# A change to a kernel

A Trainium2 kernel in raw Bass. Each change is traced through the code before it is run; then its result is given, and at the end why.

## The inputs

From the reference program:

~~~python
D_MODEL = 1024
BATCH = 1
SEQ = 256
DEPTH = 1
MIX_WIDTH = D_MODEL
SGU_GROUPS = 4
SGU_CH = D_MODEL // 8
SGU_WIDTH = SGU_GROUPS * SGU_CH
CHUNK = 128
DIFF_HEADS = 4
DIFF_QK_DIM = D_MODEL // 16
DIFF_V_DIM = 2 * DIFF_QK_DIM
DIFF_QK_WIDTH = DIFF_HEADS * 2 * DIFF_QK_DIM
DIFF_WIDTH = DIFF_HEADS * DIFF_V_DIM
Q_BLOCK = 128
IN_WIDTH = 2 * SGU_WIDTH + 2 * DIFF_QK_WIDTH + DIFF_WIDTH
MEM_LEN = 256
MEM_HEADS = 4
MEM_HEAD_DIM = D_MODEL // MEM_HEADS
MEM_WIDTH = MEM_HEADS * MEM_HEAD_DIM
N_GROUPS = 4
EXPERTS_PER_GROUP = 8
N_EXPERTS = N_GROUPS * EXPERTS_PER_GROUP
TOP_K = 2
D_EXPERT = D_MODEL // 2
EXPERT_BLOCK = 128
RMS_EPS = 1e-6
LN_EPS = 1e-5
N_MIXERS = 2
ATT_HEADS = 8
ATT_HEAD_DIM = D_MODEL // ATT_HEADS
MOBA_BLOCK = 256
MOBA_TOPK = 3
MOBA_QUERY_CHUNK = 32
MLSTM_HEADS = 8
MLSTM_DV = D_MODEL // MLSTM_HEADS
MLSTM_DQK = MLSTM_DV // 2
MLSTM_CHUNK = 64
GATE_SOFTCAP = 15.0
D_FF = 4 * D_MODEL
N_ATTN_LAYERS = (DEPTH + N_MIXERS - 1) // N_MIXERS
def setup_inputs(seed=0):
    out = dict(first_inputs(seed))
    for name, value in second_inputs(seed + 1).items():
        if name != "x":
            out[name + "_2"] = value
    return out
def setup_inputs(seed=0):
    import zlib
    import numpy as np
    out = dict(_drawn_inputs(seed))
    spreads = {}
    factors = {'sgu_ln_b': 3.914,
     'lambda_k1': 4.558,
     'lambda_q2': 4.616,
     'norm_xq': 2.844,
     'norm_mem': 3.618,
     'b_router_group': 50.016,
     'b_router_expert': 30.916,
     'norm_ffn': 3.055}
    for name, (base, spread) in spreads.items():
        noise = np.random.default_rng([zlib.crc32(name.encode()), seed]).standard_normal(out[name].shape)
        drawn = base * np.exp(spread * noise) if base else spread * noise
        out[name] = __import__('jax').numpy.asarray(drawn.astype(out[name].dtype))
    for name, factor in factors.items():
        out[name] = (out[name] * factor).astype(out[name].dtype)
    return out
~~~

## The kernel

This version passes the check below. Parts that the changes do not touch are left out, as marked.

~~~python
import math
import concourse.bass as bass
from concourse import mybir
F32 = mybir.dt.float32
I32 = mybir.dt.int32
F32R = mybir.dt.float32r
BF16 = mybir.dt.bfloat16
ALU = mybir.AluOpType
ACT = mybir.ActivationFunctionType
AX = mybir.AxisListType.X
P = 128
PIECE = 4096
UNIT = PIECE // 2
# ... lines 14 to 16 left out
TILE = 8192
# ... lines 18 to 22 left out
class Count:
    def __init__(self, nc, name, order, after=None):
        self.sem = after.sem if after else nc.alloc_semaphore(name)
        self.made = after.total if after else 0
        self.value = {key: self.made + n for n, key in enumerate(order, 1)}
        self.total = self.made + len(self.value)
    def at(self, key):
        return self.sem, self.value[key]
    def inc(self, key):
        self.made += 1
        assert self.value[key] == self.made, key
        return self.sem, 1
# ... lines 35 to 38 left out
    def inc(self):
        self.made += 1
        return self.sem, 1
# ... lines 42 to 44 left out
    def __init__(self, nc, plan, after=None):
        turn, kept, self.bank = list(range(8)), {}, {}
# ... lines 47 to 62 left out
    def freed(self, name):
        return self.free[self.bank[name]].at(name)
    def inc(self, name):
        return self.free[self.bank[name]].sem, 1
# ... lines 67 to 72 left out
    def inc(self, name):
        if name not in self.sems:
            self.sems[name] = self.nc.alloc_semaphore("load_" + name)
        return self.sems[name], 16
# ... lines 77 to 86 left out
    def at(self, name, experts):
        return self.sems[name], experts + self.AHEAD
    def inc(self, name):
        return self.sems[name], 1
FIRST_UNITS = {
# ... lines 92 to 104 left out
SECOND_UNITS = {
# ... lines 106 to 140 left out
def build_program(nc, a, out):
    _, S, D = a["x"].shape
    NH = S // P
    KC = D // P
# ... lines 145 to 151 left out
    NE = a["b_router_expert"].shape[1]
# ... lines 153 to 158 left out
    HALF = KC // 2
    JT = P // SLOTS
# ... lines 161 to 163 left out
    PE, DVE, SC, POOL, SP = nc.tensor, nc.vector, nc.scalar, nc.gpsimd, nc.sync
    at = -(-nc.sbuf_base // 32) * 32
    ring = nc.alloc_sbuf_tensor("ring", [P, RING * PIECE], F32)
    extra = nc.alloc_sbuf_tensor("extra_piece", [P, PIECE], F32)
    arena = [nc.alloc_sbuf_tensor(f"arena{i}", [P, 2048], F32) for i in range(7)]
# ... lines 169 to 181 left out
    iota = nc.alloc_sbuf_tensor("iota", [P, P], F32)
# ... lines 183 to 188 left out
    banks = [nc.alloc_psum_tensor(f"bank{i}", [P, 512], F32) for i in range(8)]
# ... lines 190 to 193 left out
    X, XN, XT = tok(arena[0]), tok(arena[1]), chunks(arena[2])
# ... lines 195 to 201 left out
    def weight_parts(name, *offsets):
        return [[rounded(f"{name}_{part}{i}", UNIT, offsets[i] + k * TILE)
# ... lines 204 to 206 left out
    parts1.append([rounded("w1_high2", UNIT, arena_at + 4 * TILE), rounded("w1_low2", UNIT, LOW1)])
    parts1.append([rounded(f"w1_{part}3", UNIT, extra_at + k * TILE) for k, part in enumerate(("high", "low"))])
    lanes2, parts2 = pieces(2, 3, 4, 5), weight_parts("w2", slot_at(6), slot_at(6) + 2 * TILE)
    parts2.append([rounded(f"w2_{part}2", UNIT, slot_at(0) + k * TILE) for k, part in enumerate(("high", "low"))])
    order1, order2 = list(FIRST_UNITS), list(SECOND_UNITS)
    dense1, dense2 = a["dense_first"], a["dense_second"]
    w_experts = a["w_experts"]
    def buffers(order, alone, three_from=None):
        of, before, held, turn, turns = {}, {}, {}, 0, (0, 1)
        for u in order:
# ... lines 217 to 220 left out
            of[u], before[u], held[b] = b, alone.get(u, held.get(b)), u
        return of, before
    buffer1, buffer2 = buffers(order1, {"om3": "qm3"}, "km0"), buffers(order2, {"o3": None})
    def place_words(place, n=1):
        return places[:, place * UNIT:(place + n) * UNIT]
    EXPERT_ORDER = [(n - j // 4, j) for n in range(NE + 1) for j in range(6) if 0 <= n - j // 4 < NE]
    def expert_words(h, n):
        block, part = divmod(h + (6 if h >= len(EXPERT_ORDER) - 2 else 2 if h >= 4 else 0), 6)
        return w_experts[block][:, part * UNIT:(part + n) * UNIT]
    loads = Loads(nc)
    lane1_sem = [nc.alloc_semaphore(f"first_lane{i}") for i in range(len(lanes1))]
    lane2_sem = [nc.alloc_semaphore(f"second_lane{i}") for i in range(len(lanes2))]
    place_sem = [nc.alloc_semaphore(f"expert_place{i}") for i in range(PLACES)]
    by_rows = [n for u in order1 for n in ([f"{u}{c}" for c in range(3)] if u[0:2] == "v." else []) + [u]]
# ... lines 235 to 245 stand in the diff
    early2 = Count(nc, "first_tokens0_then_second_tokens0", [u for u in order2 if u[0] in "voy"], early1)
    bank1 = Banks(nc, FIRST_BANKS)
    consts = Count(nc, "constants", ("zero", "ones", "half", "ident", "dist", "alibi", "iota", "tri1", "tri", "tie0", "tie", "router"))
    squares = Count(nc, "squares", ("h0", "h1", "mem0", "mem1", "xq0", "xq1", "ffn0", "ffn1", "zr0", "zr1", "z0", "z1", "pre0", "pre1"))
    meansq = Count(nc, "mean_square", ("h0", "h1", "mem0", "mem1", "sgu", "o0", "o1", "xq0", "xq1", "ffn0", "ffn1",
                                       "p0", "p1", "a0", "a1", "pre0", "pre1", "y0", "y1"))
    rstd = Count(nc, "rstd", ("h0", "h1", "mem0", "mem1", "sgu", "o0", "o1", "xq0", "xq1", "ffn0", "ffn1", "p0", "z0", "p1",
                              "z1", "a0", "a1", "pre0", "pre1", "y0", "y1"))
    mem_low_done = Count(nc, "memory_low_then_squared_low", ("all",))
    rows_v = Count(nc, "scaled_rows_v", ("xq0", "xq1"))
    rows_s = Count(nc, "scaled_rows_s", ("xq0", "xq1", "ffn0", "ffn1", "x0", "x1"))
    turned = Count(nc, "turned", ["rh", "rm", "sguw", "oT0", "oT1"] + [f"{t}{h}{c}" for t in ("xqT", "fT", "pT") for h in range(2) for c in range(2)] + ["r1"]
                   + [f"eT{h}{c}" for h in range(2) for c in range(2)] + ["r2"])
    norm_wide = Count(nc, "norm_wide", ("h0", "h1", "mem0", "mem1", "r10", "r11", "r20", "r21"))
# ... lines 260 to 267 stand in the diff
    exped = Count(nc, "exped", [u for u in heads if u[0] != "m"])
    softened = Count(nc, "softened", heads)
    probs_turned = Count(nc, "probs_turned", heads)
    applied = Count(nc, "applied", heads)
# ... lines 272 to 286 left out
    rows_low_done = Count(nc, "rows_low", (0, "1 first half", 1))
# ... lines 288 to 292 left out
    G_MIX, G_XQ, G_MEM, G_FFN, G_PRE2, G_FFN2 = range(6)
# ... lines 294 to 311 left out
    xqT = [chunks(rounded("xqT_high", 2048, arena_at + 4 * TILE)), chunks(rounded("xqT_low", 2048, LOW1))]
# ... lines 313 to 377 left out
        PE.matmul(o, lh, rh, start=start, stop=False, skip_group_check=True)
        PE.matmul(o, lh, rl, start=False, stop=False, skip_group_check=True)
        return PE.matmul(o, ll, rh, start=False, stop=stop, skip_group_check=True)
    def features(u, plan, split, unit, parts, buffer, x, ready=(), pairs=slice(0, 2 * KC)):
        PE.wait_ge(*split.at(u))
        w = [t[:, :].rearrange("p (c n) -> p c n", c=KC) for t in parts[buffer[0][u]]]
        bank = open_bank(plan, u) if pairs.start == 0 else banks[plan.bank[u]]
# ... lines 385 to 387 left out
        for n, k in order[pairs]:
            if ready and n == 0 and k % HALF == 0:
                for name in ready[k // HALF]:
                    PE.wait_ge(*plan.freed(name))
# ... lines 392 to 395 left out
    def rows(u, plan, split, unit, early, parts, buffer, x, into, first_row, n_rows, closing, ready=None,
             halves=(0, 1), row_ready=None, closed=None, between=None):
# ... lines 398 to 400 left out
        for h in halves:
            if ready:
                PE.wait_ge(*ready[h])
            for j, name in enumerate(into[h]):
                for c in range(n_rows):
                    f = first_row + c
                    if row_ready and h == halves[0]:
                        PE.wait_ge(*row_ready[c])
                    last = three(banks[plan.bank[name]][:, :], [t[:, f, h * P:(h + 1) * P] for t in x],
                                 [t[:, c, 512 * j:512 * (j + 1)] for t in w], f == 0, closing and c == n_rows - 1)
                    if between and j == 0 and c < n_rows - 1:
                        between(c)
                if closed and closing and j == 0:
                    last.then_inc(*closed.inc(name))
                if between and j == 0:
                    between(n_rows - 1)
            last.then_inc(*(early.inc(u) if h == 0 else unit.inc(u)))
    def turn(plan, tag, ready, count_tag=None, src=XN, halves=(0, 1)):
        s = src.rearrange("t h (c p) -> t h c p", p=P)
        for h in halves:
            for r in ready[h]:
                PE.wait_ge(*r)
            for c4 in range(2):
                bank = open_bank(plan, f"{tag}{h}{c4}")
                for c in range(4):
                    last = PE.transpose(bank[:, c * P:(c + 1) * P], s[:, h, 4 * c4 + c, :], ident[:, :])
                last.then_inc(*turned.inc(f"{count_tag or tag}{h}{c4}"))
    def round_high(u, order, lanes, lane_sem, parts, buffer, high, unit):
        n = order.index(u)
        turn = n // len(lanes) + (0 if order is order1 and n % len(lanes) < 2 else 1)
        SC.wait_ge(lane_sem[n % len(lanes)], 16 * turn)
        if buffer[1][u]:
            SC.wait_ge(*unit.at(buffer[1][u]))
        SC.activation(parts[buffer[0][u]][0][:, :], lanes[n % len(lanes)], ACT.Copy).then_inc(*high.inc(u))
    def evacuate(plan, name, dst, scale=1.0, func=None):
        SC.activation(dst, banks[plan.bank[name]][:, :], func or ACT.Copy, scale=scale).then_inc(*plan.inc(name))
    def evacuate_part(plan, name, dst):
        SC.activation(dst, banks[plan.bank[name]][:, 0:dst.shape[1]], ACT.Copy).then_inc(*plan.inc(name))
    def turned_highs(plan, tag, h, dst, gain, count_tag=None, groups=(0, 1)):
        for c4 in groups:
            name = f"{count_tag or tag}{h}{c4}"
            SC.wait_ge(*turned.at(name))
            for c in range(4):
                k = 4 * c4 + c
# ... lines 445 to 450 stand in the diff
    def scale_half(tag, h, dst, src):
        SC.wait_ge(*rstd.at(f"{tag}{h}"))
        SC.activation(dst[:, h, 512:1024], src[:, h, 512:1024], ACT.Copy, scale=stat(tag, h)).then_inc(*rows_s.inc(f"{tag}{h}"))
    def take_low(u, order, lanes, parts, buffer, high, split):
        n = order.index(u)
# ... lines 456 to 475 stand in the diff
        DVE.tensor_scalar(r, r, RMS_EPS, None, ALU.add).then_inc(*meansq.inc(name))
        DVE.wait_ge(*rstd.at(name))
        DVE.tensor_scalar(dst[:, h, 0:512], src[:, h, 0:512], r, None, ALU.mult).then_inc(*rows_v.inc(name))
    def rsqrt(name, s):
        POOL.wait_ge(*meansq.at(name))
        POOL.tensor_tensor(s, s, minus_half[:, 0:s.shape[1]], ALU.pow).then_inc(*rstd.inc(name))
    def load_first(u):
        n = order1.index(u)
# ... lines 484 to 486 left out
    def load_head(first, n):
        o = slice(KC + first * HEAD if first else 0, KC + (first + n) * HEAD)
        SP.dma_start(head[:, o], a["head"][:, o]).then_inc(*loads.inc(f"head{first}"))
    def load_row(name, src):
        SP.dma_start(bc[:, :], src.partition_broadcast(P).rearrange("q l n -> q (l n)")).then_inc(*loads.inc(name))
    def first_sync():
# ... lines 493 to 497 left out
        for h in range(NH):
            SP.dma_start(X[:, h, :], a["x"][0, h * P:(h + 1) * P, :]).then_inc(*loads.inc(f"x{h}"))
# ... lines 500 to 505 left out
        for half, name in enumerate(("sgu_ln_g", "sgu_ln_b")):
            SP.dma_start(bc[:, 512 * half:512 * (half + 1)],
# ... lines 508 to 540 left out
    def first_gpsimd():
        POOL.memset(ident[:, :], 0.0).then_inc(*consts.inc("zero"))
        POOL.memset(ones[:, :], 1.0).then_inc(*consts.inc("ones"))
        POOL.memset(minus_half, -0.5).then_inc(*consts.inc("half"))
# ... lines 545 to 588 left out
    def first_tensor():
        def f(u, x, ready=(), pairs=slice(0, 2 * KC)):
            features(u, bank1, split1, unit1, parts1, buffer1, x, ready, pairs)
        def r(u, x, into, first_row, n_rows, closing, ready=None, halves=(0, 1)):
            rows(u, bank1, split1, unit1, early1, parts1, buffer1, x, into, first_row, n_rows, closing, ready, halves)
        def out_rows(tag, x, unit, ready=None, halves=(0, 1)):
# ... lines 595 to 659 left out
        def token_turn(h):
            s = X.rearrange("t h (c p) -> t h c p", p=P)
            for c4 in range(2):
                PE.wait_ge(*bank1.freed(f"om.{h}.{c4}"))
# ... lines 664 to 666 left out
                last.then_inc(*turned.inc(f"fT{h}{c4}"))
        def logits_of(h):
            bank = open_bank(bank1, f"logits{h}")
            for k in range(KC):
                if k % HALF == 0:
                    PE.wait_ge(*bank1.freed(f"fT{h}{k // HALF}"))
# ... lines 673 to 688 left out
        def mem_apply(h):
            pT = scratch(h).rearrange("p (k q) -> p k q", q=S)
# ... lines 691 to 714 left out
        bank = open_bank(bank1, "rh")
# ... lines 716 to 722 left out
        bank = open_bank(bank1, "rm")
# ... lines 724 to 728 left out
        bank = open_bank(bank1, "sguw")
# ... lines 730 to 780 left out
        for half in range(2):
# ... lines 782 to 822 left out
        bank = open_bank(bank1, "ranks")
# ... lines 824 to 831 left out
    def first_scalar():
        def high(u):
            round_high(u, order1, lanes1, lane1_sem, parts1, buffer1, high1, unit1)
# ... lines 835 to 837 left out
        def rows_high(u, c):
            o = slice(512 * c, 512 * (c + 1))
            done = high1.inc(f"{u}{c}" if c < 3 else u)
            SC.activation(parts1[buffer1[0][u]][0][:, o], w_raw[:, HALF * (u == "v.1") + c, :], ACT.Copy).then_inc(*done)
        def column_highs(tag, high, raw, gain, chunks_):
            for c in chunks_:
                SC.activation(high[:, c, :], raw[:, c, :], ACT.Copy, scale=gain[:, c:c + 1]).then_inc(*t_high.inc(f"{tag}{c}"))
        def feature_out(u, dst, scale=1.0, func=None):
# ... lines 846 to 857 left out
        def diff_turn_out(u):
            qb = u % NH
            SC.wait_ge(*probs_turned.at(f"d{u}"))
            SC.activation(scratch(u)[:, 256:256 + (qb + 1) * P], banks[bank1.bank[f"t{u}"]][:, 0:(qb + 1) * P],
                          ACT.Copy).then_inc(*bank1.inc(f"t{u}"))
        def o_copy(qb):
            SC.wait_ge(*applied.at(f"d{6 + qb}"))
            SC.activation(o_sb[qb].rearrange("p h n -> p (h n)"), banks[bank1.bank[f"O{qb}"]][:, :],
                          ACT.Copy).then_inc(*o_copied.inc(qb))
# ... lines 867 to 878 left out
        def mem_out(h):
            SC.wait_ge(*applied.at(f"m{h}"))
            SC.activation(flat(omT[0][:, 2 * h:2 * h + 2, :]), banks[bank1.bank[f"mo{h}"]][:, :],
                          ACT.Copy).then_inc(*head_high.inc(f"m{h}"))
# ... lines 883 to 909 left out
        SC.activation(bias_high, sgu_bias, ACT.Copy).then_inc(*bias_split.inc("high"))
# ... lines 911 to 928 left out
        for n in range(NH):
            SC.wait_ge(*bank1.freed(f"g{n}"))
            SC.activation(mixedT[0][:, 0:4, n * P:(n + 1) * P], gated[n], ACT.Copy).then_inc(*sgu_high.inc(n))
# ... lines 932 to 1002 left out
        SC.dma_start(wr, a["w_router"].rearrange("p (c n) -> p c n", c=KC)).then_inc(*loads.inc("router"))
# ... lines 1004 to 1013 left out
        def token_chunks(h):
            SC.wait_ge(*turned.at(f"fT{h}1"))
            SC.activation(XT[:, 4:8, h * P:(h + 1) * P],
                          banks[bank1.bank[f"fT{h}1"]][:, :].rearrange("p (c t) -> p c t", c=4),
                          ACT.Copy).then_inc(*bank1.inc(f"fT{h}1"))
# ... lines 1019 to 1033 left out
        SC.activation(ones16, ones[:, :], ACT.Copy).then_inc(*rank_parts.inc("ones"))
        SC.activation(tri16, tri, ACT.Copy).then_inc(*rank_parts.inc("tri"))
# ... lines 1036 to 1038 left out
    def first_vector():
        def low(u):
            take_low(u, order1, lanes1, parts1, buffer1, high1, split1)
        def features_out(u, dst, scale, norms="rh", row_=row_h):
# ... lines 1043 to 1049 left out
        def column_lows(tag, parts, raw, gain, chunks_):
            for c in chunks_:
                DVE.wait_ge(*t_high.at(f"{tag}{c}"))
# ... lines 1053 to 1055 left out
        def rows_low(u, c):
# ... lines 1057 to 1060 left out
            DVE.tensor_tensor(p[1][:, o], w_raw[:, HALF * (u == "v.1") + c, :], p[0][:, o].bitcast(F32),
                              ALU.subtract).then_inc(*done)
# ... lines 1063 to 1128 left out
        def mem_low(h):
            DVE.wait_ge(*head_high.at(f"m{h}"))
            c = slice(2 * h, 2 * h + 2)
            DVE.tensor_tensor(flat(omT[1][:, c, :]), banks[bank1.bank[f"mo{h}"]][:, :],
                              flat(omT[0][:, c, :]).bitcast(F32), ALU.subtract).then_inc(*bank1.inc(f"mo{h}"))
# ... lines 1134 to 1139 left out
        def token_chunks(h):
            DVE.wait_ge(*turned.at(f"fT{h}0"))
            DVE.tensor_scalar(XT[:, 0:4, h * P:(h + 1) * P],
                              banks[bank1.bank[f"fT{h}0"]][:, :].rearrange("p (c t) -> p c t", c=4), 1.0, None,
                              ALU.mult).then_inc(*bank1.inc(f"fT{h}0"))
# ... lines 1145 to 1148 left out
        def token_rows_low(h):
            high, low = rows_high_low
            DVE.wait_ge(*rows_s.at(f"ffn{h}"))
            for o in (slice(0, D // (1 + h)), slice(D // 2, D))[:1 + h]:
                DVE.scalar_tensor_tensor(out=low[:, h, o], in0=X[:, h, o], scalar=stat("ffn", h),
                                         in1=high[:, h, o].bitcast(F32), op0=ALU.mult,
                                         op1=ALU.subtract).then_inc(*rows_low_done.inc("1 first half" if h and o.start == 0 else h))
# ... lines 1156 to 1190 left out
        DVE.tensor_tensor(bias_low, sgu_bias, bias_high.bitcast(F32), ALU.subtract).then_inc(*bias_split.inc("low"))
# ... lines 1192 to 1199 left out
        DVE.tensor_tensor(lam[:, 0:1], lam[:, 3:4], lam[:, 2:3], ALU.subtract).then_inc(*lam_done.inc("minus"))
# ... lines 1201 to 1223 left out
        for n in range(NH):
            DVE.wait_ge(*sgu_high.at(n))
            o = slice(n * P, (n + 1) * P)
            DVE.tensor_tensor(mixedT[1][:, 0:4, o], gated[n], mixedT[0][:, 0:4, o].bitcast(F32),
                              ALU.subtract).then_inc(*mixed.inc(n))
# ... lines 1229 to 1255 left out
        for qb in range(NH):
# ... lines 1257 to 1262 left out
            DVE.scalar_tensor_tensor(
                out=mixedT[1][:, 4:8, o], in0=banks[bank1.bank[f"oT{qb}"]][:, :].rearrange("p (h t) -> p h t", t=P),
                scalar=small[:, 1:2], in1=mixedT[0][:, 4:8, o].bitcast(F32), op0=ALU.mult,
                op1=ALU.subtract).then_inc(*bank1.inc(f"oT{qb}"))
# ... lines 1267 to 1314 left out
    def choose_experts(h):
        DVE.wait_ge(*logits_mm.at(f"logits{h}"))
        DVE.wait_ge(*rstd.at(f"ffn{h}"))
        DVE.scalar_tensor_tensor(out=logits[:, h, :], in0=banks[bank1.bank[f"logits{h}"]][:, 0:NR], scalar=stat("ffn", h),
                                 in1=rb, op0=ALU.mult, op1=ALU.add).then_inc(*bank1.inc(f"logits{h}"))
        DVE.wait_ge(*bank1.freed(f"logits{h}"))
        one, other = [P, NG, EPG, EPG], [P, NG, NG]
        DVE.tensor_tensor(ahead_e, le[:, h, :, :].unsqueeze(3).to_broadcast(one), le[:, h, :, :].unsqueeze(2).to_broadcast(one),
                          ALU.subtract).then_inc(*own_v.inc())
        apart_e = own_v.last()
        DVE.tensor_tensor(ahead_g, lg[:, h, :].unsqueeze(2).to_broadcast(other), lg[:, h, :].unsqueeze(1).to_broadcast(other),
                          ALU.subtract).then_inc(*own_v.inc())
# ... lines 1327 to 1343 left out
        DVE.scalar_tensor_tensor(out=assigned[:, h, :].rearrange("p (g e) -> p g e", g=NG), in0=wins_e[:, h, :, :],
                                 scalar=EPG - 2.5, in1=hot_g[:, h, :].unsqueeze(2).to_broadcast([P, NG, EPG]), op0=ALU.is_gt,
                                 op1=ALU.mult).then_inc(*done)
    def lead_of_choice():
# ... lines 1348 to 1353 left out
        DVE.tensor_tensor(eg, lg, top.to_broadcast([P, NH, NG]), ALU.subtract).then_inc(*chosen.inc("top"))
# ... lines 1355 to 1359 left out
        DVE.tensor_tensor(apart, m2, m1, ALU.subtract).then_inc(*own_v.inc())
# ... lines 1361 to 1370 left out
        DVE.scalar_tensor_tensor(out=place, in0=ranks[:, 0:2 * NE].rearrange("p (h n) -> p h n", h=NH), scalar=1.0,
                                 in1=assigned, op0=ALU.add, op1=ALU.mult).then_inc(*own_v.inc())
# ... lines 1373 to 1417 left out
    SP_IOTA = arena[5][:, 1792:1792 + P]
# ... lines 1419 to 1439 left out
    def gather(q, four, p, bank, width=FOUR * SLOTS):
# ... lines 1441 to 1478 left out
    def down_half(q, n, words, odd, half, signal, into=None, ht=None):
# ... lines 1480 to 1492 left out
    def scatter(q, y_made, turned_, b, h, signal, mark=None, second_half_made=None):
# ... lines 1494 to 1503 left out
        if signal:
            last.then_inc(*q.inc("scattered"))
# ... lines 1506 to 1519 left out
    def hiddenT_out(q, n, into=None):
# ... lines 1521 to 1523 left out
        SC.activation((HT if into is None else into)[:, 0:HCH * P], MISC[:, 256:256 + HCH * P], ACT.Copy).then_inc(*q.inc("hiddenT"))
    def y_high_out(q, n, b, odd, turned_, scattered, halves_done=None, bank=None):
        SC.wait_ge(*q.at("down", n + 1))
        SC.wait_ge(*q.at("scattered", scattered))
# ... lines 1528 to 1541 left out
    def build_route(q, e, b, turned_):
        DVE.wait_ge(*q.at("turned", turned_))
        first = iota[:, :].rearrange("p (j s) -> p j s", j=JT)
# ... lines 1545 to 1551 left out
    def build_lone_route(q, e, turned_):
        DVE.wait_ge(*q.at("turned", turned_))
        first = SP_IOTA.rearrange("p (j s) -> p j s", j=JT)
# ... lines 1555 to 1559 left out
    def xT_odd_out(q, four, p, layout, bank, gate_up_read, experts=FOUR):
# ... lines 1561 to 1567 left out
    def routeT_out(q, turn_, b, o, scattered, bank):
        DVE.wait_ge(*q.at("turned", turn_ + 1))
        DVE.wait_ge(*q.at("scattered", scattered))
# ... lines 1571 to 1606 left out
    def landed(h):
        begun = max(first for first, _ in EXPERT_LOADS if first <= h)
        return place_sem[begun % PLACES], 16 * sum(first % PLACES == begun % PLACES for first, _ in EXPERT_LOADS if first <= h)
# ... lines 1610 to 1658 left out
        four, before = n // FOUR, (n - 1) // 2
# ... lines 1660 to 1685 left out
    def tensor_begin():
# ... lines 1687 to 1702 left out
        PE.wait_ge(*rows_low_done.at("1 first half"))
# ... lines 1704 to 1751 left out
    last_rows_high, last_rows_low = nc.alloc_semaphore("last_rows_high"), nc.alloc_semaphore("last_rows_low")
    LAST_HT = arena[5][:, 512:1024]
    tensor_step(NE - 1)
    scalar_step(NE - 1)
# ... lines 1756 to 1763 stand in the diff
        if n >= len(lanes2):
            SP.wait_ge(*split2.at(order2[n - len(lanes2)]))
        SP.dma_start(lanes2[n % len(lanes2)], dense2[n]).then_inc(lane2_sem[n % len(lanes2)], 16)
    for i, u in enumerate(order2[0:8]):
# ... lines 1768 to 1773 left out
    for engine in engines:
# ... lines 1775 to 1826 left out
    with nc.If(spill > 0):
        scatter(q, NE, NE, LAST % 3, 0, False)
        scatter(q, NE, NE, LAST % 3, 1, False, last_pair_scattered)
        for engine in engines:
# ... lines 1831 to 1845 left out
        for engine in engines:
            engine.wait_ge(*sq.at("scattered", passes * NE))
# ... lines 1848 to 1851 left out
    tokens0_scattered = nc.alloc_semaphore("tokens0_scattered")
    scatter(q, NE, NE, LAST % 3, 0, False, tokens0_scattered, (last_rows_low, 1))
    scatter(q, NE, NE, LAST % 3, 1, True)
    bank2 = Banks(nc, SECOND_BANKS, bank1)
    x_span2 = rounded("xT_low_high", (arena_at + 2 * TILE - slot_at(8) - TILE) // 4 + 2048, slot_at(8) + TILE)
    xT2 = [chunks(x_span2[:, x_span2.shape[1] - 2048:]), chunks(x_span2[:, 0:2048])]
# ... lines 1858 to 1873 left out
    added = Count(nc, "mixed_sgu_then_added", [f"{t}{h}{j}" for t in ("a", "y") for h in range(NH) for j in range(2)], mixed)
    stored = nc.alloc_semaphore("stored")
    def second_sync():
        load_second(order2[8])
        SP.wait_ge(*z_gained.at(1))
# ... lines 1879 to 1881 left out
        SP.wait_ge(*added.at("a11"))
        load_row("ffn_post", a["norm_ffn_post_2"])
        for u in order2[25:]:
            load_second(u)
        for h in range(NH):
            for j in range(2):
                o = slice(512 * j, 512 * (j + 1))
                SP.wait_ge(*added.at(f"y{h}{j}"))
                SP.dma_start(out[0, h * P:(h + 1) * P, o], X[:, h, o]).then_inc(stored, 16)
        SP.wait_ge(stored, 16 * NH * 2)
    def second_gpsimd():
# ... lines 1893 to 1897 left out
        rsqrt("a1", small[:, 18:19])
# ... lines 1899 to 1902 left out
    def second_tensor():
        def f(u, x):
            features(u, bank2, split2, unit2, parts2, buffer2, x)
        def wide_features(u):
            PE.wait_ge(*split2.at(u))
            w_high, w_low = [t[:, :].rearrange("p (c n) -> p c n", c=KC) for t in parts2[buffer2[0][u]]]
            into = [open_bank(bank2, f"{u}.{n}") for n in range(2)]
            for n in range(2):
                for k in range(KC):
                    o = slice(n * P, (n + 1) * P)
                    PE.matmul(into[n][:, :].rearrange("p (l t) -> p l t", t=S), w_high[:, k, o], x_low_high[k],
                              start=k == 0, stop=False, skip_group_check=True)
# ... lines 1915 to 1921 stand in the diff
                for n in range(2):
                    open_bank(bank2, f"{u}.{n}")
            into = [banks[bank2.bank[f"{u}.{n}"]] for n in range(2)]
            tokens = slice(h * P, (h + 1) * P)
            for c4 in range(2):
                for n in range(2):
                    for k in range(c4 * HALF, (c4 + 1) * HALF):
                        if n == 0:
                            PE.wait_ge(*ready[k])
                        o = slice(n * P, (n + 1) * P)
                        PE.matmul(into[n][:, :].rearrange("p (l t) -> p l t", t=S)[:, :, tokens], w_high[:, k, o],
# ... lines 1933 to 1938 stand in the diff
            rows(u, bank2, split2, unit2, early2, parts2, buffer2, x, into, first_row, n_rows, closing, ready, halves,
                 row_ready, closed, between)
        def out_rows(tag, x, unit, of, halves=(0, 1), between=None):
            into = [[f"{tag}.{h}.{j}" for j in range(2)] for h in range(NH)]
            if unit == 0:
                for h in halves:
                    for j in range(2):
                        open_bank(bank2, f"{tag}.{h}.{j}")
            r(f"{tag}{unit}", x, into, 2 * unit, 2, unit == of - 1, halves=halves, closed=closed2, between=between)
# ... lines 1948 to 1964 left out
        def own_apply(h):
            pT = scratch(h)
# ... lines 1967 to 1971 left out
            hd = slice(h * DH2, (h + 1) * DH2)
            PE.matmul(bank[:, 0:S], v2[:, 0, hd], pT[:, 0:S], start=True, stop=False)
            PE.matmul(bank[:, P:S], v2[:, 1, hd], pT[:, S:S + P], start=False, stop=True).then_inc(*applied.inc(f"a{h}"))
# ... lines 1975 to 1977 left out
        def turn_sum(tag, h, src, ready, count_tag, groups=(0, 1)):
            for c4 in groups:
                PE.wait_ge(*ready[c4])
                bank = open_bank(bank2, f"{tag}{h}{c4}")
                for c in range(4):
                    o = (4 * c4 + c) * P
                    last = PE.transpose(bank[:, c * P:(c + 1) * P], src[:, h, o:o + P], ident[:, :])
                last.then_inc(*turned.inc(f"{count_tag}{h}{c4}"))
        def turn_norms(r):
            bank = open_bank(bank2, r)
            for h in range(NH):
# ... lines 1989 to 2003 stand in the diff
        f("q1", xT2)
        own_scores(0)
        own_scores(1)
        f("k1", xT2)
        f("q2", xT2)
# ... lines 2009 to 2012 left out
        f("k2", xT2)
        own_apply(0)
        own_apply(1)
        f("q3", xT2)
# ... lines 2017 to 2020 left out
        f("k3", xT2)
# ... lines 2022 to 2024 left out
        r("v1.0", xT2, [["v1.0"], ["v1.1"]], 0, 4, False)
# ... lines 2026 to 2029 left out
        r("v1.1", xT2, [["v1.0"], ["v1.1"]], 4, 4, True)
        PE.wait_ge(*bank2.freed("a1"))
# ... lines 2032 to 2042 left out
        out_rows("o", o_parts, 2, 4, (0,))
        PE.wait_ge(*bank2.freed("a6"))
        PE.wait_ge(*bank2.freed("a7"))
        out_rows("o", o_parts, 3, 4, (0,))
# ... lines 2047 to 2054 stand in the diff
            if i:
                wide_features(f"f{i}")
            if i == 1:
                turn_norms("r2")
# ... lines 2059 to 2061 left out
    def second_scalar():
        def high(u):
            round_high(u, order2, lanes2, lane2_sem, parts2, buffer2, high2, unit2)
# ... lines 2065 to 2070 left out
        def z_copy(b):
            evacuate(bank1, f"acc{b}", XN[:, b // 2, 512 * (b % 2):512 * (b % 2 + 1)])
        def z_squares(name, h, src, dump, s):
            square_sum(src[:, h, :], tok(dump)[:, h, :], f"{name}{h}", s)
        def norm_row(r):
            SC.wait_ge(*turned.at(r))
            SC.activation(row[r], banks[bank2.bank[r]][:, 0:S], ACT.Copy).then_inc(*bank2.inc(r))
# ... lines 2078 to 2086 left out
        def own_turn_out(h):
            SC.wait_ge(*probs_turned.at(f"a{h}"))
            SC.activation(scratch(h)[:, 0:3 * P], banks[bank2.bank[f"t{h}"]][:, 0:3 * P], ACT.Copy).then_inc(*bank2.inc(f"t{h}"))
        def own_out(h):
            SC.wait_ge(*applied.at(f"a{h}"))
            SC.activation(o_parts[0][:, h, :], banks[bank2.bank[f"a{h}"]][:, 0:S], ACT.Copy).then_inc(*head_high.inc(f"a{h}"))
        def small_sum(i):
            if i >= 2:
                SC.wait_ge(*sq_high.at(i - 2))
            SC.wait_ge(*unit2.at(f"f{i}"))
            for n in range(2):
                last = SC.activation(scratch(2 * (i % 2))[:, n * S:(n + 1) * S], banks[bank2.bank[f"f{i}.{n}"]][:, 0:S],
                                     ACT.Copy)
            last.then_inc(*small_sums.inc(i))
        def squared_high(i):
            kept, square = scratch(2 * (i % 2)), scratch(2 * (i % 2) + 1)
            SC.wait_ge(*kept_rows.at(i))
            if i >= 2:
# ... lines 2105 to 2117 stand in the diff
            z_squares("zr", h, XN, arena[3], small[:, 16 + 2 * h:17 + 2 * h])
        high("q0")
        SC.wait_ge(*z_gained.at(0))
        z_squares("z", 0, X, arena[4], small[:, 20:21])
        SC.wait_ge(*z_gained.at(1))
        z_squares("z", 1, X, arena[4], small[:, 21:22])
        high("k0")
        for h in range(NH):
            SC.wait_ge(*rstd.at(f"z{h}"))
            SC.wait_ge(*squares.at(f"z{h}"))
            SC.activation(X[:, h, :], X[:, h, :], ACT.Copy, scale=small[:, 16 + 2 * h:17 + 2 * h]).then_inc(*rows_s.inc(f"x{h}"))
# ... lines 2129 to 2177 left out
        for h in range(NH):
            SC.wait_ge(*added.at(f"a{h}1"))
# ... lines 2180 to 2198 left out
    def second_vector():
        def low(u):
            take_low(u, order2, lanes2, parts2, buffer2, high2, split2)
# ... lines 2202 to 2212 left out
        def z_gain(h):
            for b in (2 * h, 2 * h + 1):
                DVE.wait_ge(*bank1.freed(f"acc{b}"))
            DVE.tensor_tensor(X[:, h, :], XN[:, h, :], bc[:, :], ALU.mult).then_inc(*z_gained.inc(h))
# ... lines 2217 to 2220 left out
        def features_out(u, dst, scale):
            DVE.wait_ge(*unit2.at(u))
# ... lines 2223 to 2262 left out
        def own_low(h):
            DVE.wait_ge(*head_high.at(f"a{h}"))
            DVE.tensor_tensor(o_parts[1][:, h, :], banks[bank2.bank[f"a{h}"]][:, 0:S], o_parts[0][:, h, :].bitcast(F32),
                              ALU.subtract).then_inc(*bank2.inc(f"a{h}"))
        def add_post(tag, h, of):
            DVE.wait_ge(*rstd.at(f"{tag}{h}"))
            for j in range(2):
                o = slice(512 * j, 512 * (j + 1))
                DVE.wait_ge(*bank2.freed(f"{of}.{h}.{j}"))
                DVE.scalar_tensor_tensor(out=X[:, h, o], in0=XN[:, h, o], scalar=small[:, 16 + 2 * h:17 + 2 * h],
                                         in1=X[:, h, o], op0=ALU.mult, op1=ALU.add).then_inc(*added.inc(f"{tag}{h}{j}"))
        def value_out(j, h):
            DVE.wait_ge(*(early2 if h == 0 else unit2).at(f"v{j}.1"))
# ... lines 2276 to 2278 left out
        def norm_kept(i):
            DVE.wait_ge(*unit2.at(f"f{i}"))
# ... lines 2281 to 2290 left out
        def squared_low(i):
            DVE.wait_ge(*sq_high.at(i))
            o = slice(512 * i, 512 * (i + 1))
            DVE.tensor_tensor(hidden_parts[1][:, o], scratch(2 * (i % 2) + 1), hidden_parts[0][:, o].bitcast(F32),
                              ALU.subtract).then_inc(*sq_low.inc(i))
        DVE.wait_ge(*loads.after("gain_final", 1))
# ... lines 2297 to 2314 stand in the diff
        low("q0")
        z_mean(0)
        z_mean(1)
        widen("r1", 0, small[:, 20:21])
# ... lines 2319 to 2379 left out
        for c4 in range(2):
# ... lines 2381 to 2462 left out
~~~

## The check

Each version is built for the chip and then run in the instruction-level simulator with its race detector on. The run must end, and the outputs must be finite and agree with the reference within bounds. A version can fail by a data race, a semaphore race, a deadlock, NaN or inf, wrong values, a read of memory that it has not written, or a refusal by the build. The simulator fills memory that was never written with NaN and refuses most reads of bytes that still belong to an earlier tile.

## Change 1, to the kernel above

~~~diff
--- before.py
+++ after.py
@@ -235,11 +235,11 @@
     high1 = Count(nc, "first_high", by_rows)
     split1 = Count(nc, "first_split", by_rows)
     unit1 = Count(nc, "first_multiplied_then_second_multiplied", order1)
-    chunks_after = {"v0.0": "pT00", "f0": "eT10"}
+    around = {"v0.0": ("v0.0 first", "pT00.0", "pT00.1", "v0.0", "pT00.2", "pT10.0", "pT10.1", "pT10.2"),
+              "v0.1": ("v0.1 first", "v0.1"), "f0": ("f0", "eT10.0", "eT10.1", "eT10.2")}
     early1 = Count(nc, "first_tokens0_then_second_tokens0", [u for u in order1 if u[:2] in ("v.", "va", "ou", "vm", "om")])
-    high2 = Count(nc, "second_high", order2)
-    split2 = Count(nc, "second_split", [n for u in order2
-                                        for n in [u] + [f"{chunks_after[u]}.{c}" for c in range(3) if u in chunks_after]])
+    high2 = Count(nc, "second_high", ["v0.0 first", "v0.0", "v0.1 first", "v0.1"] + order2[2:])
+    split2 = Count(nc, "second_split", [n for u in order2 for n in around.get(u, (u,))])
     unit2 = Count(nc, "first_multiplied_then_second_multiplied", order2, unit1)
     gate_mm = Count(nc, "sgu_multiplied_then_second_first_bank", (0, 1))
     closed2 = Count(nc, "sgu_multiplied_then_second_first_bank", [f"{t}.{h}.0" for t in "oy" for h in range(2)], gate_mm)
@@ -260,8 +260,8 @@
     z_gained = Count(nc, "final_gained", ("columns", 0, 1))
     t_high = Count(nc, "turned_high", [f"{t}{c}" for t in ("hT", "memT") for c in range(KC)]
                    + [f"xqT{h}{c}" for h in range(2) for c in range(2)]
-                   + [f"pT{h}{c}" for c in range(2) for h in range(2)]
-                   + [f"eT{h}{c}" for h in range(2) for c in range(2)])
+                   + [f"pT{h}{c}{k}" for h, c in ((0, 0), (1, 0), (0, 1), (1, 1)) for k in (".0", ".1", ".2", "")]
+                   + [f"eT{h}{c}{k}" for h in range(2) for c in range(2) for k in (".0", ".1", ".2", "")])
     heads = [f"d{u}" for u in range(8)] + [f"m{h}" for h in range(MH)] + [f"a{h}" for h in range(H2)]
     scored = Count(nc, "scored", heads)
     negmax = Count(nc, "negmax", heads)
@@ -445,6 +445,8 @@
                 last = SC.activation(dst[:, k, h * P:(h + 1) * P],
                                      banks[plan.bank[f"{tag}{h}{c4}"]][:, c * P:(c + 1) * P], ACT.Copy,
                                      scale=gains[:, gain, k:k + 1])
+                if tag != "xqT" and c < 3:
+                    last.then_inc(*t_high.inc(f"{name}.{c}"))
             last.then_inc(*t_high.inc(name))
     def square_sum(src, dump, name, s):
         SC.activation(dump, src, ACT.Square, scale=ROOT_D, accum_out=s).then_inc(*squares.inc(name))
@@ -456,20 +458,24 @@
         DVE.wait_ge(*high.at(u))
         p = parts[buffer[0][u]]
         DVE.tensor_tensor(p[1][:, :], lanes[n % len(lanes)], p[0][:, :].bitcast(F32), ALU.subtract).then_inc(*split.inc(u))
-    def turned_lows(plan, tag, h, dst, gain, count_tag=None, groups=(0, 1), chunk_low=None):
+    def turned_lows(plan, tag, h, dst, gain, count_tag=None, groups=(0, 1), chunk_low=None, chunks_=range(4)):
         high, low = dst
         for c4 in groups:
             name = f"{count_tag or tag}{h}{c4}"
-            DVE.wait_ge(*t_high.at(name))
-            for c in range(4):
+            for c in chunks_:
                 k = 4 * c4 + c
+                if tag != "xqT" and c < 3:
+                    DVE.wait_ge(*t_high.at(f"{name}.{c}"))
+                elif c in (0, 3):
+                    DVE.wait_ge(*t_high.at(name))
                 o = slice(h * P, (h + 1) * P)
                 last = DVE.scalar_tensor_tensor(
                     out=low[:, k, o], in0=banks[plan.bank[f"{tag}{h}{c4}"]][:, c * P:(c + 1) * P],
                     scalar=gains[:, gain, k:k + 1], in1=high[:, k, o].bitcast(F32), op0=ALU.mult, op1=ALU.subtract)
                 if chunk_low and c4 == 0 and c < 3:
                     last.then_inc(*chunk_low.inc(f"{name}.{c}"))
-            last.then_inc(*plan.inc(f"{tag}{h}{c4}"))
+            if chunks_[-1] == 3:
+                last.then_inc(*plan.inc(f"{tag}{h}{c4}"))
     def mean_and_scale(tag, h, dst, src):
         name, r = f"{tag}{h}", stat(tag, h)
         DVE.wait_ge(*squares.at(name))
@@ -1756,8 +1762,18 @@
     vector_step(NE - 1)
     down(NE - 1, GU, LAST_HT)
     y_high_out(q, NE - 1, LAST % 3, 1, NE, LAST, last_rows_high, GU)
-    round_high("v0.0", order2, lanes2, lane2_sem, parts2, buffer2, high2, unit2)
-    round_high("v0.1", order2, lanes2, lane2_sem, parts2, buffer2, high2, unit2)
+    def half_high(u, half):
+        n, o = order2.index(u), slice(half * UNIT // 2, (half + 1) * UNIT // 2)
+        if half == 0:
+            SC.wait_ge(lane2_sem[n], 16)
+        SC.activation(parts2[buffer2[0][u]][0][:, o], lanes2[n][:, o],
+                      ACT.Copy).then_inc(*high2.inc(u if half else u + " first"))
+    def half_low(u, half):
+        n, o, p = order2.index(u), slice(half * UNIT // 2, (half + 1) * UNIT // 2), parts2[buffer2[0][u]]
+        DVE.wait_ge(*high2.at(u if half else u + " first"))
+        DVE.tensor_tensor(p[1][:, o], lanes2[n][:, o], p[0][:, o].bitcast(F32),
+                          ALU.subtract).then_inc(*split2.inc(u if half else u + " first"))
+    half_high("v0.0", 0)
     y_low_out(q, NE - 1, LAST % 3, 1, last_rows_high, last_rows_low, GU)
     def load_second(u):
         n = order2.index(u)
@@ -1915,7 +1931,7 @@
                     last = PE.matmul(into[n][:, 0:S], w_low[:, k, o], xT2[0][:, k, :], start=False, stop=k == KC - 1,
                                      skip_group_check=True)
             last.then_inc(*unit2.inc(u))
-        def first_wide_half(u, h, ready):
+        def first_wide_half(u, h, ready, between=None):
             w_high, w_low = [t[:, :].rearrange("p (c n) -> p c n", c=KC) for t in parts2[buffer2[0][u]]]
             if h == 0:
                 PE.wait_ge(*split2.at(u))
@@ -1933,6 +1949,8 @@
                                   x_low_high_half[h][k], start=k == 0, stop=False, skip_group_check=True)
                         last = PE.matmul(into[n][:, tokens], w_low[:, k, o], xT2[0][:, k, tokens], start=False,
                                          stop=k == KC - 1, skip_group_check=True)
+                    if between and c4 == 1:
+                        between(n)
             if h == 1:
                 last.then_inc(*unit2.inc(u))
         def r(u, x, into, first_row, n_rows, closing, ready=None, halves=(0, 1), closed=None, row_ready=None, between=None):
@@ -1989,15 +2007,18 @@
                 PE.wait_ge(*norm_wide.at(f"{r}{h}"))
                 last = PE.transpose(bank[:, h * P:(h + 1) * P], wide[r][:, h * P:(h + 1) * P], ident[:, :])
             last.then_inc(*turned.inc(r))
-        for h in range(NH):
-            turn_sum("pT", h, XN, [bank1.freed(f"acc{2 * h + j}") for j in range(2)], "pT")
+        def turn_final(h, c4):
+            turn_sum("pT", h, XN, [bank1.freed(f"acc{2 * h + j}") for j in range(2)], "pT", (c4,))
+        turn_final(0, 0)
+        turn_final(0, 1)
         open_pair("v0")
         v0 = [["v0.0"], ["v0.1"]]
-        PE.wait_ge(*split2.at("v0.0"))
-        r("v0.0", xT2, v0, 0, 4, False, halves=(0,),
-          row_ready=[split2.at(f"pT00.{c}") for c in range(3)] + [bank2.freed("pT00")])
-        r("v0.0", xT2, v0, 0, 4, False, [None, bank2.freed("pT10")], halves=(1,))
-        r("v0.1", xT2, v0, 4, 4, True, [bank2.freed(f"pT{h}1") for h in range(NH)])
+        for h in range(NH):
+            r("v0.0", xT2, v0, 0, 4, False, halves=(h,),
+              row_ready=[split2.at(f"pT{h}0.{c}") for c in range(3)] + [bank2.freed(f"pT{h}0")],
+              between=lambda c, h=h: turn_final(1, h) if c == (2, 3)[h] else None)
+        r("v0.1", xT2, v0, 4, 4, True, [bank2.freed(f"pT{h}1") for h in range(NH)],
+          row_ready=[split2.at(u) for u in ("v0.1 first", "v0.1 first", "v0.1", "v0.1")])
         f("q0", xT2)
         turn_norms("r1")
         f("k0", xT2)
@@ -2047,8 +2068,8 @@
         out_rows("o", o_parts, 2, 4, (1,))
         out_rows("o", o_parts, 3, 4, (1,),
                  lambda c4: turn_sum("fT", 0, X, [added.at(f"a0{j}") for j in range(2)], "eT", (c4,)))
-        first_wide_half("f0", 0, [bank2.freed(f"fT0{k // HALF}") for k in range(KC)])
-        turn_sum("fT", 1, X, [added.at(f"a1{j}") for j in range(2)], "eT")
+        first_wide_half("f0", 0, [bank2.freed(f"fT0{k // HALF}") for k in range(KC)],
+                        lambda c4: turn_sum("fT", 1, X, [added.at(f"a1{j}") for j in range(2)], "eT", (c4,)))
         first_wide_half("f0", 1, [split2.at(f"eT10.{c}") for c in range(3)] + [bank2.freed("fT10")]
                         + [bank2.freed("fT11")] * HALF)
         for i in range(NF):
@@ -2105,13 +2126,18 @@
                 SC.wait_ge(*sq_low.at(i - 2))
             SC.activation(square, kept, ACT.Square)
             SC.activation(hidden_parts[0][:, 512 * i:512 * (i + 1)], kept, ACT.Square).then_inc(*sq_high.inc(i))
+        SC.wait_ge(tokens0_scattered, 1)
+        z_copy(0)
+        half_high("v0.0", 1)
+        SC.wait_ge(*z_gained.at("columns"))
+        turned_highs(bank2, "pT", 0, xT2[0], G_PRE2, groups=(0,))
         SC.wait_ge(*q.at("scattered", NE // 2))
         z_copy(2)
-        z_copy(3)
-        SC.wait_ge(*z_gained.at("columns"))
-        for c4 in range(2):
-            for h in range(NH):
-                turned_highs(bank2, "pT", h, xT2[0], G_PRE2, groups=(c4,))
+        half_high("v0.1", 0)
+        turned_highs(bank2, "pT", 1, xT2[0], G_PRE2, groups=(0,))
+        turned_highs(bank2, "pT", 0, xT2[0], G_PRE2, groups=(1,))
+        half_high("v0.1", 1)
+        turned_highs(bank2, "pT", 1, xT2[0], G_PRE2, groups=(1,))
         for h in range(NH):
             SC.wait_ge(*bank1.freed(f"acc{2 * h}"))
             SC.wait_ge(*bank1.freed(f"acc{2 * h + 1}"))
@@ -2297,18 +2323,22 @@
         DVE.wait_ge(*loads.after("gains", 4))
         DVE.tensor_tensor(gains[:, G_PRE2, :], gains[:, G_PRE2, :], gains[:, G_FINAL, :],
                           ALU.mult).then_inc(*z_gained.inc("columns"))
+        def z_copied(b):
+            DVE.tensor_scalar(XN[:, b // 2, 512:1024], banks[b][:, :], 1.0, None, ALU.mult).then_inc(*bank1.inc(f"acc{b}"))
+        half_low("v0.0", 0)
         DVE.wait_ge(tokens0_scattered, 1)
-        for b in range(2):
-            DVE.tensor_scalar(XN[:, 0, 512 * b:512 * (b + 1)], banks[b][:, :], 1.0, None,
-                              ALU.mult).then_inc(*bank1.inc(f"acc{b}"))
-        low("v0.0")
+        z_copied(1)
         DVE.wait_ge(*z_gained.at("columns"))
-        for c4 in range(2):
-            for h in range(NH):
-                turned_lows(bank2, "pT", h, xT2, G_PRE2, None, (c4,),
-                            split2 if (h, c4) == (0, 0) else None)
-            if c4 == 0:
-                low("v0.1")
+        turned_lows(bank2, "pT", 0, xT2, G_PRE2, None, (0,), split2, (0, 1))
+        half_low("v0.0", 1)
+        turned_lows(bank2, "pT", 0, xT2, G_PRE2, None, (0,), split2, (2, 3))
+        DVE.wait_ge(*q.at("scattered", NE // 2))
+        z_copied(3)
+        turned_lows(bank2, "pT", 1, xT2, G_PRE2, None, (0,), split2)
+        half_low("v0.1", 0)
+        turned_lows(bank2, "pT", 0, xT2, G_PRE2, None, (1,))
+        half_low("v0.1", 1)
+        turned_lows(bank2, "pT", 1, xT2, G_PRE2, None, (1,))
         DVE.wait_ge(*loads.after("norm_final", 1))
         z_gain(0)
         z_gain(1)
~~~

### Trace

1. The diff, hunk by hunk.
- 235: `high2` and `split2` get new key orders, with "first" keys for half units and per-chunk keys `pT00.c`, `pT10.c`.
- 260: `t_high` gets the keys `.0`, `.1`, `.2` for every `pT` and `eT` group.
- 445: `turned_highs` increments `t_high` after each chunk when `tag != "xqT"`.
- 456: `turned_lows` waits per chunk; new argument `chunks_`; the bank is freed only when chunk 3 is included.
- 1756: `half_high` and `half_low` work on halves of `UNIT` = 2048, so 1024 columns; only `half_high("v0.0", 0)` is issued here.
- 1915, 1933: `first_wide_half` gains `between`.
- 1989: PE order of the `pT` transposes and the `v0` rows; new `row_ready` lists.
- 2047: the `fT1` transposes move inside `first_wide_half("f0", 0)`.
- 2105: ScalarE copies `acc0` and `acc2`, new order of highs.
- 2297: VectorE copies `acc1` and `acc3`, new order of lows.

2. Do the `Count` orders match issue order, as `assert self.value[key] == self.made` demands?
- `high2`: issued "v0.0 first", "v0.0", "v0.1 first", "v0.1", then "q0". The list agrees if `order2[2]` is "q0"; `SECOND_UNITS` is left out.
- `split2`: issued "v0.0 first", pT00.0, pT00.1, "v0.0", pT00.2 (chunks (2, 3), where only `c < 3` increments), pT10.0 to pT10.2, "v0.1 first", "v0.1". This is `around` key for key.
- `t_high`: ScalarE runs (h, c4) = (0,0), (1,0), (0,1), (1,1), each with ".0", ".1", ".2", "". That is the listed order. The `eT` calls are left out.
- Each instruction carries one increment: c < 3 takes the chunk key, c = 3 the group key.
- `turned`: PE now issues pT00, pT01, then `turn_final(1, 0)` at c == 2 of h = 0 and `turn_final(1, 1)` at c == 3 of h = 1. The list has pT00, pT01, pT10, pT11.

No printed count disagrees.

3. Hunks 445 and 456, run by hand for tag "pT", h = 0, c4 = 0. Let B be the value of `t_high` before the group.

ScalarE, after `SC.wait_ge(*turned.at(name))`, issues four activations. Each reads `banks[plan.bank[f"{tag}{h}{c4}"]][:, c * P:(c + 1) * P]`:
- c = 0: columns 0:128, increments to B+1 ("pT00.0")
- c = 1: columns 128:256, B+2
- c = 2: columns 256:384, B+3
- c = 3: columns 384:512, B+4 ("pT00")

VectorE before the change waited once, `DVE.wait_ge(*t_high.at(name))`, for the group key, so all four ScalarE reads of the bank had finished. Now c = 0 waits `DVE.wait_ge(*t_high.at(f"{name}.{c}"))`, which is B+1, and then reads `in0=banks[plan.bank[f"{tag}{h}{c4}"]][:, c * P:(c + 1) * P]`, columns 0:128 of the same bank on all 128 partitions.

At B+1 ScalarE goes straight to c = 1, with no wait inside its loop, and reads columns 128:256 of that bank. VectorE c = 1 (B+2) stands likewise against ScalarE c = 2, and c = 2 (B+3) against ScalarE c = 3. Only c = 3 waits for B+4 and has the bank alone.

4. Do disjoint columns, or two reads, make that safe? `banks` are `[P, 512]` F32, 2 KiB per partition, so each is one whole bank, and both engines cover all four quadrants. The Trainium skill, "PSUM — Partial Sum Buffer", states that any two different engines on one bank and quadrant at once raise `PSUM_COLLISION`. It includes a ScalarE read against a VectorE read, and disjoint columns of the bank. Its rule is to guard by bank and quadrant, not by address.

Does another wait push VectorE past B+4? Ahead of the first `turned_lows` stand `half_low("v0.0", 0)` (waits `high2` = 1), `DVE.wait_ge(tokens0_scattered, 1)`, `z_copied(1)` and `z_gained.at("columns")`, its own increment. None depends on ScalarE's chunks 1 to 3. In the other direction ScalarE waits on nothing from VectorE's lows between chunks. VectorE's read for chunk 0 and ScalarE's reads for chunks 1 to 3 of bank pT00 are therefore unordered on every schedule.

5. The other groups. Before pT10, VectorE waits for "scattered" and runs `z_copied(3)`; neither orders it after ScalarE's chunks, so pT10 has the same gap. `half_low("v0.1", 0)` waits "v0.1 first", which ScalarE issues before the pT10 highs, so pT01 is open too. `half_low("v0.1", 1)` waits "v0.1", issued before the pT11 highs, so pT11 is open as well. The `eT` groups use tag "fT" and take the same per-chunk waits. Tag "xqT" keeps the whole-group wait at c = 0.

6. A cycle of waits in the new order?
- PE `turn_final(0, 0)` needs `acc0` freed: `z_copy(0)` on ScalarE after `tokens0_scattered`. `turn_final(0, 1)` needs `acc1`: `z_copied(1)`.
- v0.0, h = 0, row 2 needs pT00.2, behind `half_low("v0.0", 1)`, whose high precedes the pT00 highs.
- `turn_final(1, 0)` needs `z_copy(2)`, which ScalarE reaches after the pT00 highs.
- h = 1 rows need the pT10 lows, behind `z_copied(3)` and the pT10 highs; PE has issued pT10 by then.
- `turn_final(1, 1)` needs `acc3`, already copied.
- In `first_wide_half`, `between(n)` runs at c4 == 1, after the `ready[k]` waits of n = 0, and needs `added` a10 and a11. The VectorE order there is left out.

The printed waits all point backward. What `open_bank` waits for is left out.

7. The half units as PE operands. With `w` read as `t[:, c, 512 * j:512 * (j + 1)]` and four rows in 2048 columns, rows 0 and 1 lie in half 0 and rows 2 and 3 in half 1. For v0.0, pT00.0 comes after "v0.0 first" in `split2`, and pT00.2 after "v0.0", so each row finds its half. For v0.1 `row_ready` names the halves directly. Whether `rows` also waits on `split.at(u)` is in lines 398 to 400, left out.

`half_high` drops `SC.wait_ge(*unit.at(buffer[1][u]))`; for the first two units `held.get(b)` is None. The lane wait agrees: `turn` was 0 + 1, so 16.

8. The accumulator copies. `z_copied(b)` writes `XN[:, b // 2, 512:1024]`, right for b = 1 and 3; `z_copy` writes 0:512 for b = 0 and 2. Each bank has one reader and one increment, after a wait on the matching scatter. ScalarE and VectorE may both read PSUM. No space is added.

9. Weighing. The counts, shapes and half-unit waits close on printed lines, and no printed wait forms a cycle. The fault of steps 3 and 4 is present on every schedule and is met at the first `pT` group, bank pT00: VectorE reads chunk 0 while ScalarE may still read chunks 1 to 3. A refusal or hang from left-out lines is only possible. The forecast is a PSUM bank conflict, reported as a data race.

Verdict before the run: it fails with a data race (chance of passing: 14 in 100).

### Result

The version failed with a data race.

~~~text
PsumBankConflict: PSUM bank conflict (core 0): DVE READ(bank4) and the earlier Activation READ(bank4) both use PSUM bank 4, partitions 0-31, and nothing orders them: the earlier instruction is Activation instruction #323 and engine DVE is only synchronized with Activation instructions through #320.
Prior Instruction I-7876 : ACT Activation out=[dt.float32r@xT_low_high_5926_set+11008:[[12288, 128], [1, 128]]] in=[dt.float32@bank4_set+384:[[512, 128], [1, 128]], 0, dt.float32@gains_set+35:[[48, 128], [1, 1]], 0] func=ActivationFunctionType.Copy  update:S[turned_high]++1
Current Instruction I-8283 : DVE TensorScalarPtr wait:S[turned_high]>=21 out=[dt.float32r@xT_low_high_5926_set:[[12288, 128], [1, 128]]] in=[dt.float32@bank4_set:[[512, 128], [1, 128]], dt.float32@gains_set+32:[[48, 128], [1, 1]], dt.float32@xT_low_high_5926_set+10240:[[12288, 128], [1, 128]]] op0=AluOpType.mult reverse0=False op1=AluOpType.subtract reverse1=False apply_transpose=False is_tensor_scalar_addr=False is_scalar_tensor_tensor=True is_tensor_tensor_scan=False negate_second_output=False  update:S[second_split]++1
~~~

## Trying a fix

Steps 3 and 4 found it: DVE's `turned_high` >= 21 is pT00.0, covering Activation only through #320, while #323 reads bank4 at +384. Step 5's groups share the slip. VectorE must wait for the whole group's key before its first bank read; the shared `turned_lows` mends all.

~~~diff
--- before.py
+++ after.py
@@ -465,7 +465,5 @@
             for c in chunks_:
                 k = 4 * c4 + c
-                if tag != "xqT" and c < 3:
-                    DVE.wait_ge(*t_high.at(f"{name}.{c}"))
-                elif c in (0, 3):
+                if c == chunks_[0]:
                     DVE.wait_ge(*t_high.at(name))
                 o = slice(h * P, (h + 1) * P)
~~~

Every VectorE read of a turned bank now follows all four ScalarE reads of it. No count changes, since the chunk increments stay, and no tile is added. No new cycle appears: ScalarE's four chunks wait on no low of their group, and `half_low("v0.0", 1)` needs only a high issued before pT00. The main risk is a second fault, hidden so far, in the reordered transposes or left-out lines; a pass is more likely. Chance of passing: 77 in 100.

The patched version passed the check.

The run confirms that waiting for the group key ahead of a group's first bank read removes the conflict, in the simulator only, since the patched version was not run on a chip. The patch cures the fault. It gives up the lows' overlap with ScalarE's later chunk reads of the same bank; the half units and the new order stay. No printed wait uses the chunk keys of `t_high` any more.

## Why change 1 failed

The deciding rule is in the Trainium skill, "PSUM — Partial Sum Buffer": two engines may not use one bank and quadrant at once, reads and disjoint columns included. Before the change, the single group wait ahead of the chunk loop protected these reads. A chip would be harmed too whenever the two reads overlap in time: the skill reports a collision error and mostly wrong data for colliding readers.

The trace in hindsight. The forecast was right, and steps 3 and 4 decided it. Steps 2, 5, 6 and 7 rested in part on left-out lines (`SECOND_UNITS`, the `eT` calls, `open_bank`, part of `buffers`, the head of `rows`). The results settle that the build accepted the counts and, with the patched version's pass, that the run ends. That version keeps `half_high`, `half_low`, the `row_ready` lists and the split accumulator copies, which supports steps 7 and 8 in the simulator. The further conflicts of step 5 (pT10, pT01, pT11, `eT`) were not reported; the patched version's whole-group wait covers every group whose lows go through `turned_lows`; for `eT` those calls are left out.

To carry over. When a wait between two different engines that read or write one PSUM bank and quadrant is refined from the whole group to single column chunks, check whether the first engine can still be using that bank and quadrant when the second starts. Disjoint columns and read against read give no protection within one bank and quadrant.
